# A change to a kernel

A Trainium2 kernel in Tile. Each change is traced through the code before it is run; then its result is given, and at the end why.

## The inputs

From the reference program:

~~~python
D_MODEL = 1024
BATCH = 1
SEQ = 512
DEPTH = 1
N_META = 16
CHUNK = 128
PAD_FRONT = CHUNK - N_META
D_MIX = D_MODEL
RET_HEADS = 4
RET_DK = D_MIX // 2 // RET_HEADS
RET_DV = D_MIX // 2 // RET_HEADS
MLSTM_HEADS = 4
MLSTM_DH = D_MIX // 2 // MLSTM_HEADS
CONV_K = 5
N_EXPERTS = 16
EC_CAPACITY = 2
D_FF = 128 * ((8 * D_MODEL // 3 + 127) // 128)
ROPE_BASE = 10000.0
EPS = 1e-6
NEG = -1e30
RET_QK = RET_HEADS * RET_DK
RET_V = RET_HEADS * RET_DV
ML_W = MLSTM_HEADS * MLSTM_DH
N_GATES = 4 * MLSTM_HEADS
PROJ_SIZES = (RET_QK, RET_QK, RET_V, RET_V, ML_W, ML_W, ML_W, ML_W, N_GATES)
PROJ_COLS = sum(PROJ_SIZES)
SPLIT_AT = tuple(int(s) for s in np.cumsum(PROJ_SIZES)[:-1])
kernel_name = 'hybrid_retention_mlstm_ec_block'
_drawn_inputs = setup_inputs
def setup_inputs(seed: int = 0) -> dict:
    key = jax.random.key(seed)
    ks = jax.random.split(key, 17)
    f32 = jnp.float32
    nrm = jax.random.normal
    x = nrm(ks[0], (BATCH, SEQ, D_MODEL), f32)
    meta_tokens = nrm(ks[1], (N_META, D_MODEL), f32)
    mix_norm_g = 1.0 + 0.05 * nrm(ks[2], (DEPTH, D_MODEL), f32)
    w_in = nrm(ks[3], (DEPTH, D_MODEL, PROJ_COLS), f32) * (D_MODEL ** -0.5)
    f_bias = jnp.tile(jnp.linspace(3.0, 6.0, MLSTM_HEADS, dtype=f32), 2)
    base_gates = jnp.concatenate([jnp.zeros((2 * MLSTM_HEADS,), f32), f_bias])
    b_gates = base_gates[None, :] + 0.1 * nrm(ks[4], (DEPTH, N_GATES), f32)
    conv_w = nrm(ks[5], (DEPTH, CONV_K, 2 * ML_W), f32) * (CONV_K ** -0.5)
    conv_b = 0.01 * nrm(ks[6], (DEPTH, 2 * ML_W), f32)
    scales = 5.0 + jnp.arange(RET_HEADS, dtype=f32)
    gamma_logit = jnp.log(2.0 ** scales - 1.0)
    ret_decay_logit = gamma_logit[None, None, :] + 0.05 * nrm(ks[7], (DEPTH, 2, RET_HEADS), f32)
    ret_gn_g = 1.0 + 0.05 * nrm(ks[8], (DEPTH, RET_V), f32)
    mlstm_gn_g = 1.0 + 0.05 * nrm(ks[9], (DEPTH, ML_W), f32)
    w_out = nrm(ks[10], (DEPTH, D_MIX, D_MODEL), f32) * (D_MIX ** -0.5)
    ffn_norm_g = 1.0 + 0.05 * nrm(ks[11], (DEPTH, D_MODEL), f32)
    w_router = nrm(ks[12], (DEPTH, D_MODEL, N_EXPERTS), f32) * (D_MODEL ** -0.5)
    w_gate = nrm(ks[13], (DEPTH, N_EXPERTS, D_MODEL, D_FF), f32) * (D_MODEL ** -0.5)
    w_up = nrm(ks[14], (DEPTH, N_EXPERTS, D_MODEL, D_FF), f32) * (D_MODEL ** -0.5)
    w_down = nrm(ks[15], (DEPTH, N_EXPERTS, D_FF, D_MODEL), f32) * (D_FF ** -0.5)
    final_norm_g = 1.0 + 0.05 * nrm(ks[16], (D_MODEL,), f32)
    return {'x': x, 'meta_tokens': meta_tokens, 'mix_norm_g': mix_norm_g, 'w_in': w_in,
            'b_gates': b_gates, 'conv_w': conv_w, 'conv_b': conv_b,
            'ret_decay_logit': ret_decay_logit, 'ret_gn_g': ret_gn_g, 'mlstm_gn_g': mlstm_gn_g,
            'w_out': w_out, 'ffn_norm_g': ffn_norm_g, 'w_router': w_router, 'w_gate': w_gate,
            'w_up': w_up, 'w_down': w_down, 'final_norm_g': final_norm_g}
def setup_inputs(seed=0):
    import zlib
    import numpy as np
    out = dict(_drawn_inputs(seed))
    spreads = {}
    factors = {'conv_b': 6.93, 'ret_gn_g': 2.959, 'mlstm_gn_g': 2.676, 'ffn_norm_g': 3.454}
    for name, (base, spread) in spreads.items():
        noise = np.random.default_rng([zlib.crc32(name.encode()), seed]).standard_normal(out[name].shape)
        drawn = base * np.exp(spread * noise) if base else spread * noise
        out[name] = jnp.asarray(drawn.astype(out[name].dtype))
    for name, factor in factors.items():
        out[name] = (out[name] * factor).astype(out[name].dtype)
    return out
~~~

## The kernel

This version passes the check below. Parts that the changes do not touch are left out, as marked.

~~~python
from contextlib import ExitStack
import concourse.bass as bass
import concourse.tile as tile
from concourse import mybir
from concourse._compat import with_exitstack
F32 = mybir.dt.float32
F32R = mybir.dt.float32r
I32 = mybir.dt.int32
U32 = mybir.dt.uint32
AF = mybir.ActivationFunctionType
ALU = mybir.AluOpType
AX = mybir.AxisListType
PSUM = bass.MemoryType.PSUM
DRAM = bass.MemoryType.DRAM
N = 528
NMETA = 16
D = 1024
KT = 8
H = 4
DH = 128
F = 2816
FT = 22
E = 16
CAP = 66
EPS = 1e-6
HALVES = ((0, 256), (256, 272))
TILES = ((0, 128), (128, 128), (256, 16), (272, 128), (400, 128))
OFF = 400
TW = 928
SLABS = 10
RB = 6
RT = 88
@with_exitstack
def block_kernel(ctx: ExitStack, tc: tile.TileContext, a, out):
    nc = tc.nc
    P = 128
    def bcast(ap, n, offset=0):
        return bass.AP(tensor=ap.tensor, offset=ap.offset + offset, ap=[[0, P], [1, n]])
    keep = ctx.enter_context(tc.tile_pool(name="keep", bufs=1))
    dram = ctx.enter_context(tc.tile_pool(name="scratch", bufs=1, space=DRAM))
    u_rows = dram.tile([N, D], F32, name="u_rows")
    h_rows = dram.tile([N, D], F32, name="h_rows")
    ident = keep.tile([P, P], F32, name="ident")
    nc.sync.dma_start(ident, a["ident"])
    eps_t = keep.tile([P, 1], F32, name="eps_t")
    nc.vector.memset(eps_t, EPS)
    idx_t = keep.tile([P, E], I32, name="idx_t")
    val_t = keep.tile([P, E], F32, name="val_t")
# ... lines 49 to 87 stand in the diff
    nc.vector.memset(pick[:, P - 1:P].bitcast(F32), 1.0)
    mhalf = cst.tile([P, 6], F32, name="mhalf")
    nc.gpsimd.memset(mhalf, -0.5)
    w2 = []
    for i in range(2):
        t2h = cst.tile([P, 272], F32R, name=f"w2h{i}")
        t2l = cst.tile([P, 272], F32R, name=f"w2l{i}")
        nc.gpsimd.memset(t2h.bitcast(F32), 0.0)
        nc.gpsimd.memset(t2l.bitcast(F32), 0.0)
        w2.append((t2h, t2l))
    w2n = [0]
    gbias = cst.tile([P, 1], F32, name="gbias")
    wg_raw = gk.tile([P, KT, 4, H], F32, name="wg_raw")
    nc.sync.dma_start(wg_raw.rearrange("p k g h -> p (k g h)"), a["w_in_g"])
    for g in range(4):
        nc.sync.dma_start(gbias[32 * g:32 * g + H], a["b_gates"][g * H:(g + 1) * H])
    conv_w = cst.tile([P, KT, 5], F32, name="conv_w")
    conv_b = cst.tile([P, KT], F32, name="conv_b")
    gn = cst.tile([P, KT], F32, name="gn")
    center = cst.tile([P, P], F32, name="center")
    center_r = cst.tile([P, P], F32R, name="center_r")
    lg = cst.tile([P, 2 * H], F32, name="lg")
    rstd = cst.tile([P, N], F32, name="rstd")
    ssq = cst.tile([P, 5], F32, name="ssq")
    nc.vector.memset(ssq, 1.0)
    rcol = cst.tile([P, 5], F32, name="rcol")
    for i in range(5):
        n = min(P, N - i * P)
        hr = gk.tile([P, D], F32, name="hrow", bufs=2)
# ... lines 117 to 123 stand in the diff
    nc.sync.dma_start(center, a["center"])
    nc.vector.tensor_copy(center_r, center)
    wg_h = gk.tile([P, KT, P], F32R, name="wg_h")
    wg_l = gk.tile([P, KT, P], F32R, name="wg_l")
    nc.gpsimd.memset(wg_h.bitcast(F32), 0.0)
    nc.gpsimd.memset(wg_l.bitcast(F32), 0.0)
    wgh4 = wg_h.rearrange("p k (g c) -> p k g c", g=4)[:, :, :, :H]
    wgl4 = wg_l.rearrange("p k (g c) -> p k g c", g=4)[:, :, :, :H]
    for g in range(4):
        nc.vector.tensor_copy(wgh4[:, :, g], wg_raw[:, :, g])
        nc.vector.tensor_sub(wgl4[:, :, g], wg_raw[:, :, g], wgh4[:, :, g])
    def project(ps, i, h, l):
        l0, ln = HALVES[i]
        for k in range(KT):
            wh = h[:, k * P:(k + 1) * P]
            wl = l[:, k * P:(k + 1) * P]
# ... lines 140 to 151 stand in the diff
    for i in range(4):
        nc.tensor.transpose(pt[:, i * P:(i + 1) * P], rcol[:, i:i + 1].to_broadcast([P, P]), ident)
    nc.vector.tensor_copy(rstd[:, :512], pt)
    pt = psum("acc")
    nc.tensor.transpose(pt[:, :16], rcol[:16, 4:5].to_broadcast([16, P]), ident[:16, :16])
    nc.vector.tensor_copy(rstd[:, 512:], pt[:, :16])
    for i, (l0, ln) in enumerate(HALVES):
        nc.vector.tensor_mul(pre[:, l0:l0 + ln], gps[i][:, :ln], rstd[:, l0:l0 + ln])
# ... lines 160 to 206 stand in the diff
        for t in range(len(TILES)):
            t0 = TILES[t][0]
# ... lines 209 to 257 stand in the diff
                t0 = TILES[t][0]
                o = ps[:, (t - lo) * DH:(t - lo + 1) * DH]
                if mat is ident:
                    nc.tensor.transpose(o, vT[:, t0:t0 + P], ident)
                else:
                    nc.tensor.matmul(o, vT[:, t0:t0 + P], mat, start=True, stop=True)
# ... lines 264 to 276 stand in the diff
                                    op0=ALU.mult, op1=ALU.add)
            for j in range(1, 5):
                nc.vector.scalar_tensor_tensor(acc, xq[:, j:j + N], conv_w[:, c, j:j + 1], acc,
                                               op0=ALU.mult, op1=ALU.add)
# ... lines 281 to 300 stand in the diff
                sl = slice(l0, l0 + ln)
                nc.vector.tensor_mul(t1[:, sl], ps[i][:, :ln], cosr[:, sl])
# ... lines 303 to 321 stand in the diff
            wl = wk.tile([P, 272], F32R, name="wt_l", bufs=3)
        else:
            wh, wl = w2[w2n[0] % 2]
            w2n[0] += 1
        tn = TILES[i][1]
        nc.scalar.activation(wh[:tn, :ln], wf[:tn, :ln], AF.Copy)
        nc.vector.tensor_sub(wl[:tn, :ln], wf[:tn, :ln], wh[:tn, :ln])
        return wh, wl
    def scores(p, i, l0, ln):
        s = psum("s")
        ks = slice(TILES[i][0], TILES[i][0] + P)
        (qh, ql), (kh, kl) = p["q"], p["k"]
        nc.tensor.matmul(s[:, :ln], kh[:, ks], qh[:, l0:l0 + ln], start=True, stop=False)
        nc.tensor.matmul(s[:, :ln], kh[:, ks], ql[:, l0:l0 + ln], start=False, stop=False)
        nc.tensor.matmul(s[:, :ln], kl[:, ks], qh[:, l0:l0 + ln], start=False, stop=True)
        return s
    def weigh(ps, p, i, w, ln, start, stop):
        vh, vl = p["v"]
        nc.tensor.matmul(ps[:, :ln], vh[:, i], w[0][:, :ln], start=start, stop=False)
        nc.tensor.matmul(ps[:, :ln], vl[:, i], w[0][:, :ln], start=False, stop=False)
        nc.tensor.matmul(ps[:, :ln], vh[:, i], w[1][:, :ln], start=False, stop=stop)
# ... lines 343 to 349 stand in the diff
            den = psum("acc")
            use = [[i for i, (t0, tn) in enumerate(TILES) if (t0 < l0 + ln if d == 0 else t0 + tn > l0)]
                   for d in range(2)]
            todo = [(i, d) for i in range(len(TILES)) for d in range(2) if i in use[d]]
            for i, (t0, tn) in enumerate(TILES):
                s = scores(p, i, l0, ln)
                for d in range(2):
                    if i not in use[d]:
                        continue
# ... lines 359 to 365 stand in the diff
                        nc.gpsimd.affine_select(ev, ev, pattern=[[sg, ln]], base=sg * (l0 - t0),
                                                channel_multiplier=-sg, compare_op=ALU.is_ge, fill=0.0)
                    nc.vector.tensor_mul(ev, s[:tn, :ln], ev)
                    w = weights_split(e, i, ln)
                    weigh(ps[d], p, i, w, ln, i == use[d][0], i == use[d][-1])
# ... lines 371 to 413 stand in the diff
            nc.sync.dma_start(sp, spread(vd))
            s2 = sp.rearrange("p r c -> p (r c)")
            nc.gpsimd.tensor_scalar(s2, s2, 1.0 / DH, EPS, op0=ALU.mult, op1=ALU.add)
            nc.gpsimd.tensor_tensor(s2, s2, mhalf[:RT], op=ALU.pow)
# ... lines 418 to 442 stand in the diff
                s = scores(p, i, l0, ln)
                e = wk.tile([P, 272], F32, name="e", bufs=3)
# ... lines 445 to 549 stand in the diff
        nc.vector.tensor_reduce(mx, lt, axis=AX.X, op=ALU.max)
        nc.vector.tensor_tensor(lt, lt, mx[:, :, None].to_broadcast([RT, RB, E]), op=ALU.subtract)
        nc.scalar.activation(lt, lt, AF.Exp)
        nc.vector.tensor_reduce(mx, lt, axis=AX.X, op=ALU.add)
        nc.vector.reciprocal(mx, mx)
        nc.vector.tensor_tensor(lt, lt, mx[:, :, None].to_broadcast([RT, RB, E]), op=ALU.mult)
        at = op.tile([E, N], F32, name="at", bufs=1)
        for hf in range(2):
            pa = pp.tile([P, 512], F32, name="s", bufs=2)
            for b in range(3):
                nc.tensor.transpose(pa[:E, b * RT:(b + 1) * RT], lt[:, 3 * hf + b], ident[:RT, :RT])
            nc.vector.tensor_copy(at[:, hf * 264:(hf + 1) * 264], pa[:E, :264])
        vi = op.tile([48, 72], F32, name="vi", bufs=1)
        nc.vector.memset(vi, 0.0)
        ix = op.tile([E, 72], U32, name="ix", bufs=1)
        for r in range(9):
            sl = slice(8 * r, 8 * r + 8)
            nc.vector.max(out=vi[0:E, sl], in_=at)
            nc.vector.max_index(out=ix[:, sl], in_max=vi[0:E, sl], in_values=at)
            if r < 8:
                nc.vector.match_replace(out=at, in_to_replace=vi[0:E, sl], in_values=at, imm_value=-1.0)
        nc.vector.tensor_copy(vi[32:48], ix)
        pv = pp.tile([P, 512], F32, name="s", bufs=2)
        nc.tensor.transpose(pv[:72, :48], vi, ident[:48, :48])
        nc.vector.tensor_copy(idx_t[:72], pv[:72, 32:48])
        nc.vector.tensor_copy(val_t[:72], pv[:72, 0:E])
        for b in range(RB):
            rows = op.tile([RT, D], F32, name="hr")
            ur = op.tile([RT, D], F32, name="ur")
            for hf in range(2):
                pr = pp.tile([P, 512], F32, name="pj", bufs=2)
                for j in range(4):
                    nc.tensor.transpose(pr[:RT, j * P:(j + 1) * P], hT[:, 4 * hf + j, b * RT:(b + 1) * RT], ident)
                cs = slice(hf * 512, (hf + 1) * 512)
# ... lines 584 to 588 left out
def experts(tc, a, bcast, ident, eps_t, idx_t, val_t, u_rows, h_rows, out):
    nc = tc.nc
    P = 128
    with ExitStack() as ctx:
        sl = ctx.enter_context(tc.tile_pool(name="slabs", bufs=SLABS))
# ... lines 594 to 597 left out
        ps = ctx.enter_context(tc.tile_pool(name="eps", bufs=8, space=PSUM))
        def bank():
            return ps.tile([P, 512], F32, name="bank")
# ... lines 601 to 615 left out
            xh = ex.tile([P, KT, CAP], F32R, name="x_h")
            xl = ex.tile([P, KT, CAP], F32R, name="x_l")
# ... lines 618 to 625 left out
        def wide(w, e, x):
            src = w[e].rearrange("(p k) f -> p k f", k=KT)
# ... lines 628 to 639 left out
        def gate(e, x):
# ... lines 641 to 661 left out
        def down(e, hT):
            src = a["w_down"][e].rearrange("(p r) d -> p (r d)", r=FT)
# ... lines 664 to 686 left out
        for e in range(E):
# ... lines 688 to 690 left out
            hT = hidden(hid)
# ... lines 692 to 708 left out
def _layout(inputs):
# ... lines 710 to 715 left out
    h = np.concatenate([arr("meta_tokens"), arr("x")[0]], axis=0)
    w_in = arr("w_in")[0]
    def feat(c0):
        return w_in[:, c0:c0 + DH].reshape(KT, DH, DH).transpose(1, 0, 2).reshape(DH, KT * DH)
    cols = []
    for b in (2048, 0):
        for hd in range(H):
            cols += [b + c0 + hd * DH for c0 in (0, 512, 1024, 1536)]
    pos = np.arange(N, dtype=f32)
    inv = (f32(10000.0) ** (-np.arange(64, dtype=f32) / f32(64))).astype(f32)
    ang = inv[:, None] * pos[None, :]
    cos, sin = np.cos(ang).astype(f32), np.sin(ang).astype(f32)
    d = np.arange(TW)[None, :] - np.arange(DH)[:, None] - OFF
    parts = lambda v: c(v.reshape(KT, DH).T)
    return {
        "hT": c(h.T).reshape(KT, DH, N),
        "w_in_f": np.stack([feat(x) for x in cols]),
        "h": h,
        "w_in_g": c(w_in[:, 4096:].reshape(KT, DH, 16).transpose(1, 0, 2).reshape(DH, KT * 16)),
        "mix_norm_g": parts(arr("mix_norm_g")[0]),
        "b_gates": c(arr("b_gates")[0].reshape(16, 1)),
        "conv_w": c(arr("conv_w")[0].reshape(5, KT, DH).transpose(2, 1, 0)),
        "conv_b": parts(arr("conv_b")[0]),
        "ret_decay_logit": c(arr("ret_decay_logit")[0].reshape(1, 2 * H)),
        "gn": parts(np.concatenate([arr("ret_gn_g")[0], arr("mlstm_gn_g")[0]])),
        "w_out": c(arr("w_out")[0].reshape(KT, DH, KT, DH).transpose(2, 1, 0, 3).reshape(KT, DH, KT * DH)),
        "ffn_norm_gT": parts(arr("ffn_norm_g")[0]),
        "ffn_norm_g": c(arr("ffn_norm_g")),
        "final_norm_g": c(arr("final_norm_g").reshape(1, D)),
        "w_router": c(arr("w_router")[0].reshape(KT, DH, E).transpose(1, 0, 2)),
        "w_gate": c(arr("w_gate")[0]),
        "w_up": c(arr("w_up")[0]),
        "w_down": c(arr("w_down")[0]),
        "ident": np.eye(DH, dtype=f32),
# ... lines 750 to 757 stand in the diff
    from concourse.bass_utils import run_bass_kernel_spmd
    arrays = _layout(inputs)
    nc = bacc.Bacc("TRN2", target_bir_lowering=False, num_devices=1)
    aps = {n: nc.dram_tensor("in_" + n, v.shape, mybir.dt.from_np(v.dtype), kind="ExternalInput").ap()
           for n, v in arrays.items()}
    out = nc.dram_tensor("out_0", (N - NMETA, D), F32, kind="ExternalOutput").ap()
    with tile.TileContext(nc) as tc:
        block_kernel(tc, aps, out)
    r = run_bass_kernel_spmd(nc, [{"in_" + n: v for n, v in arrays.items()}], core_ids=[0])
    return r.results[0]["out_0"].reshape(1, N - NMETA, D)
~~~

## The check

Each version is built for the chip and then run in the instruction-level simulator with its race detector on. The run must end, and the outputs must be finite and agree with the reference within bounds. A version can fail by a data race, a semaphore race, a deadlock, NaN or inf, wrong values, a read of memory that it has not written, or a refusal by the build. The simulator fills memory that was never written with NaN and refuses most reads of bytes that still belong to an earlier tile. Tile gives a tile its slot at its first write; tiles of one tag take their slots in the order in which the code first writes them, while other ready work may be reordered; a deadlock over slots is found when the kernel is built.

## Change 1, to the kernel above

~~~diff
--- before.py
+++ after.py
@@ -49,39 +49,51 @@
     mixer(tc, a, bcast, ident, eps_t, idx_t, val_t, u_rows, h_rows)
     experts(tc, a, bcast, ident, eps_t, idx_t, val_t, u_rows, h_rows, out)
 def mixer(tc, a, bcast, ident, eps_t, idx_t, val_t, u_rows, h_rows):
-    nc = tc.nc
-    P = 128
     with ExitStack() as ctx:
         tc.swap_default_side()
-        yp = ctx.enter_context(tc.tile_pool(name="yp", bufs=1))
+        mp = ctx.enter_context(tc.tile_pool(name="mp", bufs=1))
+        wp = ctx.enter_context(tc.tile_pool(name="wp", bufs=3))
         tc.swap_default_side()
         pp = ctx.enter_context(tc.tile_pool(name="pp", bufs=1, space=PSUM))
         dr = ctx.enter_context(tc.tile_pool(name="rows", bufs=1, space=DRAM))
-        y_h = yp.tile([P, KT, N], F32R, name="y_h")
-        y_l = yp.tile([P, KT, N], F32R, name="y_l")
         with ExitStack() as mctx:
-            token_mixer(tc, mctx, a, bcast, ident, eps_t, pp, dr, y_h, y_l)
-        out_and_route(tc, a, bcast, ident, eps_t, yp, pp, y_h, y_l, idx_t, val_t, u_rows, h_rows)
-def token_mixer(tc, ctx, a, bcast, ident, eps_t, pp, dr, y_h, y_l):
+            rest = token_mixer(tc, mctx, a, bcast, ident, eps_t, mp, wp, pp, dr)
+        route(tc, a, bcast, ident, eps_t, mp, pp, rest, idx_t, val_t, u_rows, h_rows)
+def weave(slow, fast, ratio, hooks=()):
+    hooks = dict(hooks)
+    n = 0
+    for _ in slow:
+        if n in hooks:
+            hooks.pop(n)()
+        n += 1
+        for _ in range(ratio):
+            if next(fast, None) is None:
+                break
+    for h in sorted(hooks):
+        hooks[h]()
+    for _ in fast:
+        pass
+def token_mixer(tc, ctx, a, bcast, ident, eps_t, mp, wp, pp, dr):
     nc = tc.nc
     P = 128
     cst = ctx.enter_context(tc.tile_pool(name="cst", bufs=1))
-    wp = ctx.enter_context(tc.tile_pool(name="wp", bufs=2))
     early = ExitStack()
     gk = early.enter_context(tc.tile_pool(name="early", bufs=1))
     def psum(tag):
         return pp.tile([P, 512], F32, name=tag, bufs={"pj": 2, "s": 2, "acc": 4}[tag])
-    x_h = cst.tile([P, KT, N], F32R, name="x_h")
-    x_l = cst.tile([P, KT, N], F32R, name="x_l")
+    y_h = mp.tile([P, KT, N], F32R, name="y_h")
+    y_l = mp.tile([P, KT, N], F32R, name="y_l")
+    x_h = mp.tile([P, KT, N], F32R, name="big0")
+    x_l = mp.tile([P, KT, N], F32R, name="big1")
     g_mix = cst.tile([P, KT], F32, name="g_mix")
     nc.sync.dma_start(g_mix, a["mix_norm_g"])
     for k in range(KT):
-        xk = gk.tile([P, N], F32, name="xk", bufs=3)
+        xk = gk.tile([P, N], F32, name="xk", bufs=6)
         nc.sync.dma_start(xk, a["hT"][k])
         nc.scalar.activation(x_h[:, k], xk, AF.Copy, scale=g_mix[:, k:k + 1])
         nc.vector.scalar_tensor_tensor(x_l[:, k], xk, g_mix[:, k:k + 1], x_h[:, k],
                                        op0=ALU.mult, op1=ALU.subtract)
-    ones_f = cst.tile([P, P], F32, name="ones_f")
+    ones_f = mp.tile([P, P], F32, name="ones_f")
     nc.vector.memset(ones_f, 1.0)
     pick = cst.tile([P, 2 * P - 1], F32R, name="pick")
     nc.vector.memset(pick.bitcast(F32), 0.0)
@@ -117,7 +129,6 @@
         nc.sync.dma_start(hr[:n], a["h"][i * P:i * P + n])
         junk = gk.tile([P, D], F32, name="junk")
         nc.scalar.activation(junk[:n], hr[:n], AF.Square, accum_out=ssq[:n, i:i + 1])
-    nc.sync.dma_start(lg, bcast(a["ret_decay_logit"], 2 * H))
     nc.sync.dma_start(conv_w, a["conv_w"])
     nc.sync.dma_start(conv_b, a["conv_b"])
     nc.sync.dma_start(gn, a["gn"])
@@ -140,12 +151,14 @@
             nc.tensor.matmul(ps[:, :ln], wh, x_h[:, k, l0:l0 + ln], start=(k == 0), stop=False)
             nc.tensor.matmul(ps[:, :ln], wh, x_l[:, k, l0:l0 + ln], start=False, stop=False)
             nc.tensor.matmul(ps[:, :ln], wl, x_h[:, k, l0:l0 + ln], start=False, stop=(k == KT - 1))
+            yield 1
     pre = gk.tile([P, N], F32, name="pre")
     wgh = wg_h.rearrange("p k c -> p (k c)")
     wgl = wg_l.rearrange("p k c -> p (k c)")
     gps = [psum("acc") for _ in HALVES]
     for i in range(2):
-        project(gps[i], i, wgh, wgl)
+        for _ in project(gps[i], i, wgh, wgl):
+            pass
     nc.gpsimd.tensor_scalar(rcol, ssq, 1.0 / D, EPS, op0=ALU.mult, op1=ALU.add)
     nc.gpsimd.tensor_tensor(rcol, rcol, mhalf[:, :5], op=ALU.pow)
     pt = psum("acc")
@@ -160,47 +173,42 @@
     nmb_d = dr.tile([2, H, N], F32, name="nmb_d")
     thr_d = dr.tile([2, H, N], F32, name="thr_d")
     gcol = cst.tile([P, len(TILES), 36], F32, name="gcol")
-    def log1p_exp(e, u, t):
-        nc.scalar.activation(t, u, AF.Ln)
-        nc.vector.scalar_tensor_tensor(u, u, 1.0, e, op0=ALU.subtract, op1=ALU.subtract)
-        nc.vector.tensor_sub(u, u, t)
     def gate_rows():
         ones_r = gk.tile([36, N], F32, name="ones_r")
         nc.gpsimd.memset(ones_r, 1.0)
         li = gk.tile([36, N], F32, name="li")
-        fx = gk.tile([36, N], F32, name="fx")
         nc.gpsimd.memset(li, 0.0)
+        w = N + 2 * H
+        fx = gk.tile([P, w], F32, name="fx")
         nc.gpsimd.memset(fx, 0.0)
-        ea = gk.tile([36, N], F32, name="ea")
-        ua = gk.tile([36, N], F32, name="ua")
-        la = gk.tile([36, N], F32, name="la")
-        eg = gk.tile([P, 2 * H], F32, name="eg")
-        ug = gk.tile([P, 2 * H], F32, name="ug")
-        tg = gk.tile([P, 2 * H], F32, name="tg")
-        nc.scalar.activation(fx[0:H], pre[64:68], AF.Identity, bias=gbias[64:68])
-        nc.scalar.activation(fx[32:36], pre[96:100, ::-1], AF.Identity, bias=gbias[96:100])
+        nc.sync.dma_start(fx[:, N:], bcast(a["ret_decay_logit"], 2 * H))
+        ea = gk.tile([P, w], F32, name="ea")
+        ua = gk.tile([P, w], F32, name="ua")
+        la = gk.tile([P, w], F32, name="la")
+        nc.scalar.activation(fx[0:H, :N], pre[64:68], AF.Identity, bias=gbias[64:68])
+        nc.scalar.activation(fx[32:36, :N], pre[96:100, ::-1], AF.Identity, bias=gbias[96:100])
+        nc.scalar.activation(ea, fx, AF.Abs)
+        nc.scalar.activation(ea, ea, AF.Exp, scale=-1.0)
+        nc.vector.tensor_scalar(ua, ea, 1.0, None, op0=ALU.add)
+        nc.scalar.activation(la, ua, AF.Ln)
         nc.scalar.activation(li[0:H], pre[0:H], AF.Identity, bias=gbias[0:H])
         nc.scalar.activation(li[32:36], pre[32:36, ::-1], AF.Identity, bias=gbias[32:36])
-        nc.scalar.activation(ea, fx, AF.Abs)
-        nc.scalar.activation(eg, lg, AF.Abs)
-        nc.scalar.activation(ea, ea, AF.Exp, scale=-1.0)
-        nc.scalar.activation(eg, eg, AF.Exp, scale=-1.0)
-        nc.vector.tensor_scalar(ua, ea, 1.0, None, op0=ALU.add)
-        nc.vector.tensor_scalar(ug, eg, 1.0, None, op0=ALU.add)
-        log1p_exp(ea, ua, la)
-        log1p_exp(eg, ug, tg)
-        nc.vector.scalar_tensor_tensor(lg, lg, 0.0, ug, op0=ALU.min, op1=ALU.add)
+        nc.vector.scalar_tensor_tensor(ua, ua, 1.0, ea, op0=ALU.subtract, op1=ALU.subtract)
+        nc.vector.tensor_sub(ua, ua, la)
         nc.vector.scalar_tensor_tensor(fx, fx, 0.0, ua, op0=ALU.min, op1=ALU.add)
+        nc.vector.tensor_copy(lg[:, :H], fx[:, N:N + H])
+        nc.vector.tensor_scalar(lg[:, H:], fx[:, N + H:], -1.0, None, op0=ALU.mult)
         bc = gk.tile([36, N], F32, name="bc")
-        nc.vector.tensor_tensor_scan(bc, ones_r, fx, 0.0, ALU.mult, ALU.add)
+        mx = gk.tile([36, N], F32, name="mx")
+        nc.vector.tensor_tensor_scan(bc, ones_r, fx[:36, :N], 0.0, ALU.mult, ALU.add)
         nc.vector.tensor_sub(li, li, bc)
-        nc.vector.tensor_tensor_scan(ea, ones_r, li, 0.0, ALU.mult, ALU.max)
+        nc.vector.tensor_tensor_scan(mx, ones_r, li, 0.0, ALU.mult, ALU.max)
         nat = gk.tile([36, 3, N], F32, name="nat")
         nc.gpsimd.memset(nat, 0.0)
         def natural(s, src, sc):
             nc.vector.tensor_scalar(nat[0:H, s], src[0:H], sc, None, op0=ALU.mult)
             nc.vector.tensor_scalar(nat[32:36, s], src[32:36, ::-1], sc, None, op0=ALU.mult)
-        natural(0, ea, -1.0)
+        natural(0, mx, -1.0)
         natural(1, li, 1.0)
         for d in range(2):
             nc.sync.dma_start(nmb_d[d], nat[32 * d:32 * d + H, 0])
@@ -209,49 +217,55 @@
             pt = psum("acc")
             nc.tensor.transpose(pt[:, :36], nat[:, 1, t0:t0 + P], ident[:36, :36])
             nc.vector.tensor_copy(gcol[:, t], pt[:, :36])
-        nc.vector.tensor_add(bc, bc, ea)
+        nc.vector.tensor_add(bc, bc, mx)
         nc.scalar.activation(bc, bc, AF.Exp, scale=-1.0)
         natural(2, bc, 1.0)
         for d in range(2):
             nc.sync.dma_start(thr_d[d], nat[32 * d:32 * d + H, 2])
+        nc.sync.dma_start(thr, thr_d.rearrange("d h (p c) -> p (d h) c", c=6))
+    thr = cst.tile([RT, 2 * H, 6], F32, name="thr")
     gate_rows()
     early.close()
     wk = ctx.enter_context(tc.tile_pool(name="wk", bufs=2, reuse_waits="tile"))
     cosr = cst.tile([P, N], F32, name="cosr")
     sinr = cst.tile([P, N], F32, name="sinr")
-    nc.sync.dma_start(cosr, a["cos"])
-    nc.sync.dma_start(sinr, a["sin"])
-    dpos = cst.tile([P, TW], F32, name="dpos")
-    dneg = cst.tile([P, TW], F32, name="dneg")
-    nc.sync.dma_start(dpos, a["dpos"])
-    nc.sync.dma_start(dneg, a["dneg"])
-    def feature(j):
-        t = wp.tile([P, KT * P], F32, name="w_raw", bufs=3)
-        nc.gpsimd.dma_start(t, a["w_in_f"][j])
+    dtab = cst.tile([P, TW], F32, name="dtab")
+    def load_tables():
+        nc.sync.dma_start(cosr, a["cos"])
+        nc.sync.dma_start(sinr, a["sin"])
+        nc.sync.dma_start(dtab, a["dtab"])
+        nc.gpsimd.tensor_mul(cosr, cosr, rstd)
+        nc.gpsimd.tensor_mul(sinr, sinr, rstd)
+    def piece(src):
+        t = wp.tile([P, KT * P], F32, name="w_raw", bufs=2)
+        nc.scalar.dma_start(t, src)
         h = wp.tile([P, KT * P], F32R, name="w_h")
         l = wp.tile([P, KT * P], F32R, name="w_l")
         nc.scalar.activation(h, t, AF.Copy)
         nc.gpsimd.tensor_sub(l, t, h)
-        ps = [psum("pj") for _ in HALVES]
+        return h, l
+    def feature(j, ps):
+        h, l = piece(a["w_in_f"][j])
         for i in range(2):
-            project(ps[i], i, h, l)
-        return ps
-    def scaled(j, name, bufs=2, pad=0):
-        ps = feature(j)
-        t = wk.tile([P, N + 2 * pad], F32, name=name, bufs=bufs)
+            ps.append(psum("pj"))
+            yield from project(ps[i], i, h, l)
+    def scaled(j, t, pad=0):
+        ps = []
+        yield from feature(j, ps)
         for i, (l0, ln) in enumerate(HALVES):
             nc.vector.tensor_mul(t[:, pad + l0:pad + l0 + ln], ps[i][:, :ln], rstd[:, l0:l0 + ln])
-        return t
     def halves(fp, scale, tag):
         h = wk.tile([P, N], F32R, name=tag + "_h")
         l = wk.tile([P, N], F32R, name=tag + "_l")
         nc.vector.tensor_scalar(h, fp, scale, None, op0=ALU.mult)
         nc.vector.scalar_tensor_tensor(l, fp, scale, h, op0=ALU.mult, op1=ALU.subtract)
         return h, l
-    def values(j, mat):
-        vT = scaled(j, "vT", 1)
+    def values(j, mat, p):
+        vT = wk.tile([P, N], F32, name="vT", bufs=1)
+        yield from scaled(j, vT)
         vh = wk.tile([P, len(TILES), DH], F32R, name="v_h")
         vl = wk.tile([P, len(TILES), DH], F32R, name="v_l")
+        p["v"] = vh, vl
         for lo, hi in ((0, 3), (3, 5)):
             ps = psum("s")
             for t in range(lo, hi):
@@ -264,13 +278,17 @@
             v = ps[:, :(hi - lo) * DH].rearrange("p (t c) -> p t c", c=DH)
             nc.scalar.activation(vh[:, lo:hi], v, AF.Copy)
             nc.vector.tensor_sub(vl[:, lo:hi], v, vh[:, lo:hi])
-        return vh, vl
-    def mlstm_project(hd):
-        qk = []
+            yield 1
+    def mlstm_project(p, hd):
+        nmb = wk.tile([P, 2, N], F32, name="nmb")
+        nc.sync.dma_start(nmb, bass.AP(tensor=nmb_d.tensor, offset=nmb_d[0, hd].offset,
+                                       ap=[[0, P], [H * N, 2], [1, N]]))
+        p["nmb"] = nmb
         for s in range(2):
-            xq = scaled(4 * hd + s, "xq", 2, 2)
+            xq = wk.tile([P, N + 4], F32, name="xq")
             nc.gpsimd.memset(xq[:, 0:2], 0.0)
             nc.gpsimd.memset(xq[:, N + 2:N + 4], 0.0)
+            yield from scaled(4 * hd + s, xq, 2)
             c = s * H + hd
             acc = wk.tile([P, N], F32, name="acc")
             nc.vector.tensor_scalar(acc, xq[:, 0:N], conv_w[:, c, 0:1], conv_b[:, c:c + 1],
@@ -281,20 +299,17 @@
             th = xq[:, :N]
             nc.scalar.activation(th, acc, AF.Tanh, scale=0.5)
             nc.vector.scalar_tensor_tensor(acc, th, 1.0, acc, op0=ALU.add, op1=ALU.mult)
-            qk.append(halves(acc, 0.5 * DH ** -0.5 if s == 0 else 0.5, "q" if s == 0 else "k"))
-        v = values(4 * hd + 2, ident)
-        gate = scaled(4 * hd + 3, "gate", 3)
+            p["qk"[s]] = halves(acc, 0.5 * DH ** -0.5 if s == 0 else 0.5, "qk"[s])
+        yield from values(4 * hd + 2, ident, p)
+        gate = wk.tile([P, N], F32, name="gate", bufs=3)
+        yield from scaled(4 * hd + 3, gate)
         nc.scalar.activation(gate, gate, AF.Tanh, scale=0.5)
-        nmb = []
-        for d in range(2):
-            t = wk.tile([P, N], F32, name=f"nmb{d}")
-            nc.sync.dma_start(t, bcast(nmb_d[d, hd:hd + 1], N))
-            nmb.append(t)
-        return dict(q=qk[0], k=qk[1], v=v, gate=gate, nmb=nmb)
-    def retention_project(hd):
-        qk = []
+        p["gate"] = gate
+    def retention_project(p, hd):
+        dec = wk.tile([P, TW], F32, name="dec", bufs=1)
         for s in range(2):
-            ps = feature(16 + 4 * hd + s)
+            ps = []
+            yield from feature(16 + 4 * hd + s, ps)
             t1 = wk.tile([P, N], F32, name="xq")
             t2 = wk.tile([P, N], F32, name="acc")
             for i, (l0, ln) in enumerate(HALVES):
@@ -303,19 +318,20 @@
                 nc.vector.tensor_mul(t2[0:64, sl], ps[i][64:128, :ln], sinr[64:128, sl])
                 nc.vector.tensor_mul(t2[64:128, sl], ps[i][0:64, :ln], sinr[0:64, sl])
             nc.gpsimd.tensor_add(t1, t1, t2)
-            qk.append(halves(t1, DH ** -0.5 if s == 0 else 1.0, "q" if s == 0 else "k"))
-        v = values(16 + 4 * hd + 2, center)
-        gate = scaled(16 + 4 * hd + 3, "gate", 3)
+            p["qk"[s]] = halves(t1, DH ** -0.5 if s == 0 else 1.0, "qk"[s])
+        yield from values(16 + 4 * hd + 2, center, p)
+        gate = wk.tile([P, N], F32, name="gate", bufs=3)
+        yield from scaled(16 + 4 * hd + 3, gate)
         th = wk.tile([P, N], F32, name="acc")
         nc.scalar.activation(th, gate, AF.Tanh, scale=0.5)
         nc.vector.scalar_tensor_tensor(gate, th, 1.0, gate, op0=ALU.add, op1=ALU.mult)
-        dec = wk.tile([P, TW], F32, name="dec", bufs=1)
-        nc.gpsimd.tensor_scalar(dec, dneg, lg[:, H + hd:H + hd + 1], None, op0=ALU.mult)
-        nc.vector.scalar_tensor_tensor(dec, dpos, lg[:, hd:hd + 1], dec, op0=ALU.mult, op1=ALU.add)
+        p["gate"] = gate
+        nc.gpsimd.tensor_scalar(dec, dtab, lg[:, H + hd:H + hd + 1], None, op0=ALU.mult)
+        nc.vector.scalar_tensor_tensor(dec, dtab, lg[:, hd:hd + 1], dec, op0=ALU.mult, op1=ALU.min)
         nc.scalar.activation(dec, dec, AF.Exp)
         nc.gpsimd.affine_select(dec, dec, pattern=[[1, TW]], base=-OFF, channel_multiplier=-1,
                                 compare_op=ALU.not_equal, fill=2.0)
-        return dict(q=qk[0], k=qk[1], v=v, gate=gate, dec=dec)
+        p["dec"] = dec
     def weights_split(wf, i, ln):
         if TILES[i][1] == P:
             wh = wk.tile([P, 272], F32R, name="wt_h", bufs=3)
@@ -343,7 +359,7 @@
     def spread(ap2):
         return ap2.rearrange("r (p c) -> p r c", c=6)
     def mlstm_attend(p, hd):
-        num = [wk.tile([P, N], F32, name=f"num{d}") for d in range(2)]
+        num = []
         drow = wk.tile([2, N], F32, name="drow", bufs=1)
         for l0, ln in HALVES:
             ps = [psum("acc") for _ in range(2)]
@@ -359,7 +375,7 @@
                     full = (t0 + tn - 1 <= l0) if d == 0 else (t0 >= l0 + ln - 1)
                     e = wk.tile([P, 272], F32, name="e", bufs=3)
                     ev = e[:tn, :ln]
-                    nc.scalar.activation(ev, p["nmb"][d][:tn, l0:l0 + ln], AF.Exp,
+                    nc.scalar.activation(ev, p["nmb"][:tn, d, l0:l0 + ln], AF.Exp,
                                          bias=gcol[:tn, i, 32 * d + hd:32 * d + hd + 1])
                     if not full:
                         sg = 1 if d == 0 else -1
@@ -371,43 +387,44 @@
                     pk = pick[:, P - 1 - d:2 * P - 1 - d]
                     nc.tensor.matmul(den[:, :ln], pk, w[0][:, :ln], start=(i, d) == todo[0], stop=False)
                     nc.tensor.matmul(den[:, :ln], pk, w[1][:, :ln], start=False, stop=(i, d) == todo[-1])
+                    yield 1
             nc.scalar.activation(drow[:, l0:l0 + ln], den[:2, :ln], AF.Abs)
             for d in range(2):
+                if l0 == 0:
+                    num.append(wk.tile([P, N], F32, name="num", bufs=4))
                 nc.scalar.activation(num[d][:, l0:l0 + ln], ps[d][:, :ln], AF.Copy)
         dd = dr.tile([2, N], F32, name="den_d", bufs=2)
         nc.sync.dma_start(dd, drow)
-        sp = wk.tile([RT, 2, 2, 6], F32, name="sp")
-        nc.sync.dma_start(sp[:, 0], spread(dd))
-        nc.sync.dma_start(sp[:, 1], spread(thr_d[:, hd]))
-        nc.vector.tensor_tensor(sp[:, 0], sp[:, 0], sp[:, 1], op=ALU.max)
-        nc.vector.tensor_scalar(sp[:, 0], sp[:, 0], 2.0, None, op0=ALU.mult)
-        nc.vector.reciprocal(sp[:, 1], sp[:, 0])
+        sp = wk.tile([RT, 2, 6], F32, name="sp")
+        nc.sync.dma_start(sp, spread(dd))
+        nc.vector.tensor_tensor(sp, sp, thr[:, hd::H], op=ALU.max)
+        nc.vector.tensor_scalar(sp, sp, 2.0, None, op0=ALU.mult)
+        nc.vector.reciprocal(sp, sp)
         rd = dr.tile([2, N], F32, name="rden_d", bufs=2)
-        nc.sync.dma_start(spread(rd), sp[:, 1])
+        nc.sync.dma_start(spread(rd), sp)
         p["num"] = num
-        p["rb"] = []
-        for d in range(2):
-            rb = wk.tile([P, N], F32, name="rb", bufs=3)
-            nc.sync.dma_start(rb, bcast(rd[d:d + 1], N))
-            p["rb"].append(rb)
-    def variance(p, k, ps, direct):
-        sq = wk.tile([P, N], F32, name="sqv", bufs=1)
-        z = wk.tile([P, N], F32, name="z", bufs=3)
-        for i, (l0, ln) in enumerate(HALVES):
-            nc.scalar.activation(sq[:, l0:l0 + ln], ps[i][:, :ln], AF.Square)
-            nc.scalar.activation(z[:, l0:l0 + ln], ps[i][:, :ln], AF.Copy, scale=gn[:, k:k + 1])
-        var = [psum("acc") for _ in HALVES]
-        for i, (l0, ln) in enumerate(HALVES):
-            nc.tensor.matmul(var[i][:, :ln], ones_f, sq[:, l0:l0 + ln], start=True, stop=True)
-        rb = wk.tile([P, N], F32, name="rb", bufs=3)
+        rb = wk.tile([P, 2, N], F32, name="rb2", bufs=1)
+        nc.sync.dma_start(rb, bass.AP(tensor=rd.tensor, offset=rd.offset, ap=[[0, P], [N, 2], [1, N]]))
+        p["rb"] = rb
+    def variance(p, k, ps, i, direct, z):
+        l0, ln = HALVES[i]
+        if i == 0:
+            p["sq"] = wk.tile([P, N], F32, name="sqv", bufs=1)
+            p["vrow"] = wk.tile([1, N], F32, name="vrow", bufs=1)
+            p["rb"] = wk.tile([P, N], F32, name="rb")
+            p["z"] = z
+        sq, vrow, rb = p["sq"], p["vrow"], p["rb"]
+        h = slice(l0, l0 + ln)
+        nc.scalar.activation(sq[:, h], ps[:, :ln], AF.Square)
+        var = psum("acc")
+        nc.tensor.matmul(var[:, :ln], ones_f, sq[:, h], start=True, stop=True)
         if direct:
-            for i, (l0, ln) in enumerate(HALVES):
-                nc.scalar.activation(rb[:, l0:l0 + ln], var[i][:, :ln], AF.Sqrt, scale=1.0 / DH, bias=eps_t)
-                nc.vector.reciprocal(rb[:, l0:l0 + ln], rb[:, l0:l0 + ln])
+            nc.scalar.activation(rb[:, h], var[:, :ln], AF.Sqrt, scale=1.0 / DH, bias=eps_t)
+            nc.vector.reciprocal(rb[:, h], rb[:, h])
         else:
-            vrow = wk.tile([1, N], F32, name="vrow", bufs=1)
-            for i, (l0, ln) in enumerate(HALVES):
-                nc.scalar.activation(vrow[:, l0:l0 + ln], var[i][:1, :ln], AF.Copy)
+            nc.scalar.activation(vrow[:, h], var[:1, :ln], AF.Copy)
+        nc.scalar.activation(z[:, h], ps[:, :ln], AF.Copy, scale=gn[:, k:k + 1])
+        if i == 1 and not direct:
             vd = dr.tile([1, N], F32, name="var_d", bufs=2)
             nc.sync.dma_start(vd, vrow)
             sp = wk.tile([RT, 1, 6], F32, name="spv")
@@ -418,25 +435,22 @@
             rd = dr.tile([1, N], F32, name="rstd_d", bufs=2)
             nc.sync.dma_start(spread(rd), sp)
             nc.sync.dma_start(rb, bcast(rd, N))
-        p["z"] = z
-        p["rb"] = rb
     def mlstm_norm(p, hd):
         n0, n1 = p["num"]
-        nc.vector.tensor_mul(n0, n0, p["rb"][0])
-        nc.gpsimd.tensor_mul(n1, n1, p["rb"][1])
+        nc.vector.tensor_mul(n0, n0, p["rb"][:, 0])
+        nc.gpsimd.tensor_mul(n1, n1, p["rb"][:, 1])
         nc.vector.tensor_add(n0, n0, n1)
         nc.vector.scalar_tensor_tensor(n0, p["gate"], 1.0, n0, op0=ALU.add, op1=ALU.mult)
         nh, nl = y_h[:, H + hd], y_l[:, H + hd]
         nc.vector.tensor_copy(nh, n0)
         nc.gpsimd.tensor_sub(nl, n0, nh)
-        ps = [psum("acc") for _ in HALVES]
         for i, (l0, ln) in enumerate(HALVES):
-            nc.tensor.matmul(ps[i][:, :ln], center_r, nh[:, l0:l0 + ln], start=True, stop=False)
-            nc.tensor.matmul(ps[i][:, :ln], center_r, nl[:, l0:l0 + ln], start=False, stop=True)
-        variance(p, H + hd, ps, False)
+            ps = psum("acc")
+            nc.tensor.matmul(ps[:, :ln], center_r, nh[:, l0:l0 + ln], start=True, stop=False)
+            nc.tensor.matmul(ps[:, :ln], center_r, nl[:, l0:l0 + ln], start=False, stop=True)
+            variance(p, H + hd, ps, i, False, n0)
     def retention_attend(p, hd):
-        out = []
-        for l0, ln in HALVES:
+        for h, (l0, ln) in enumerate(HALVES):
             ps = psum("acc")
             for i, (t0, tn) in enumerate(TILES):
                 o = l0 - t0 + OFF
@@ -445,105 +459,128 @@
                 nc.vector.tensor_mul(e[:tn, :ln], s[:tn, :ln], p["dec"][:tn, o:o + ln])
                 w = weights_split(e, i, ln)
                 weigh(ps, p, i, w, ln, i == 0, i == len(TILES) - 1)
-            out.append(ps)
-        variance(p, hd, out, hd == H - 1)
-    def finish(p, k):
-        z = p["z"]
+                yield 1
+            if h == 0:
+                z = wk.tile([P, N], F32, name="num", bufs=4)
+            variance(p, hd, ps, h, hd >= H - 2, z)
+            if hd == H - 1:
+                finish(p, hd, h)
+    def finish(p, k, half=None):
+        sl = slice(0, N) if half is None else slice(HALVES[half][0], HALVES[half][0] + HALVES[half][1])
+        z = p["z"][:, sl]
         if k < H:
-            nc.vector.scalar_tensor_tensor(z, z, 0.5, p["rb"], op0=ALU.mult, op1=ALU.mult)
-            nc.vector.tensor_mul(z, z, p["gate"])
+            nc.vector.scalar_tensor_tensor(z, z, 0.5, p["rb"][:, sl], op0=ALU.mult, op1=ALU.mult)
+            nc.vector.tensor_mul(z, z, p["gate"][:, sl])
         else:
-            nc.vector.tensor_mul(z, z, p["rb"])
-        nc.scalar.activation(y_h[:, k], z, AF.Copy)
-        nc.vector.tensor_sub(y_l[:, k], z, y_h[:, k])
+            nc.vector.tensor_mul(z, z, p["rb"][:, sl])
+        nc.scalar.activation(y_h[:, k, sl], z, AF.Copy)
+        nc.vector.tensor_sub(y_l[:, k, sl], z, y_h[:, k, sl])
     units = [("m", hd) for hd in range(H)] + [("r", hd) for hd in range(H)]
-    st = []
+    st = [dict() for _ in units]
     def prj(u):
         kind, hd = units[u]
-        if u == H:
-            nc.gpsimd.tensor_mul(cosr, cosr, rstd)
-            nc.gpsimd.tensor_mul(sinr, sinr, rstd)
-        st.append(mlstm_project(hd) if kind == "m" else retention_project(hd))
+        return mlstm_project(st[u], hd) if kind == "m" else retention_project(st[u], hd)
     def att(u):
         kind, hd = units[u]
-        if kind == "m":
-            mlstm_attend(st[u], hd)
-        else:
-            retention_attend(st[u], hd)
+        return mlstm_attend(st[u], hd) if kind == "m" else retention_attend(st[u], hd)
     def fin(u):
         kind, hd = units[u]
         finish(st[u], hd if kind == "r" else H + hd)
+    wr = mp.tile([P, KT, E], F32, name="wr")
+    g_ffn = mp.tile([P, KT], F32, name="g_ffn")
+    wo = {}
+    def out_matmul(dt, ks, i):
+        l0, ln = HALVES[i]
+        ps = psum("pj")
+        for j, k in enumerate(ks):
+            h = wo[dt][0][:, k * P:(k + 1) * P]
+            l = wo[dt][1][:, k * P:(k + 1) * P]
+            nc.tensor.matmul(ps[:, :ln], h, y_h[:, k, l0:l0 + ln], start=(j == 0), stop=False)
+            nc.tensor.matmul(ps[:, :ln], h, y_l[:, k, l0:l0 + ln], start=False, stop=False)
+            nc.tensor.matmul(ps[:, :ln], l, y_h[:, k, l0:l0 + ln], start=False, stop=(j == len(ks) - 1))
+            yield ps
+    def out_project():
+        hT = mp.tile([P, KT, N], F32, name="big0")
+        wl7 = mp.tile([P, KT, 2, P], F32R, name="big1")
+        order = (4, 5, 6, 7, 0, 1, 2)
+        for dt in range(KT):
+            wo[dt] = piece(a["w_out"][dt])
+            xT = wk.tile([P, N], F32, name="acc")
+            nc.sync.dma_start(xT, a["hT"][dt])
+            for c in range(2):
+                eng = nc.gpsimd if c else nc.vector
+                eng.tensor_copy(wl7[:, dt, c], wo[dt][c][:, 3 * P:4 * P])
+            for i, (l0, ln) in enumerate(HALVES):
+                for ps in out_matmul(dt, order, i):
+                    yield 1
+                nc.vector.tensor_add(hT[:, dt, l0:l0 + ln], ps[:, :ln], xT[:, l0:l0 + ln])
+        st.append((hT, wl7))
+    for _ in prj(0):
+        pass
     n = len(units)
-    prj(0)
     for u in range(n):
+        hooks = {}
+        if u == 2:
+            hooks[0] = load_tables
+        if u >= 1 and units[u - 1][0] == "m":
+            hooks[3] = lambda v=u - 1: mlstm_norm(st[v], units[v][1])
+        if u >= 2 and units[u - 2][0] == "m":
+            hooks[1] = lambda v=u - 2: fin(v)
+        if u >= 1 and units[u - 1][0] == "r":
+            hooks[0 if u == n - 1 else 3] = lambda v=u - 1: fin(v)
         if u + 1 < n:
-            prj(u + 1)
-        att(u)
-        if u >= 1 and units[u - 1][0] == "m":
-            mlstm_norm(st[u - 1], units[u - 1][1])
-        if u >= 2:
-            fin(u - 2)
-    fin(n - 2)
-    fin(n - 1)
-def out_and_route(tc, a, bcast, ident, eps_t, yp, pp, y_h, y_l, idx_t, val_t, u_rows, h_rows):
+            weave(att(u), prj(u + 1), 5 if units[u][0] == "m" else 6, hooks)
+        else:
+            nc.sync.dma_start(wr, a["w_router"])
+            nc.sync.dma_start(g_ffn, a["ffn_norm_gT"])
+            for k in range(KT):
+                nc.gpsimd.tensor_scalar(wr[:, k], wr[:, k], g_ffn[:, k:k + 1], None, op0=ALU.mult)
+            weave(att(u), out_project(), 6, hooks)
+    hT, wl7 = st[-1]
+    lgp = [psum("acc") for _ in HALVES]
+    sacc = wk.tile([P, N], F32, name="xq")
+    for dt in range(KT):
+        sq = wk.tile([P, N], F32, name="acc")
+        for i, (l0, ln) in enumerate(HALVES):
+            sl = slice(l0, l0 + ln)
+            ps = psum("pj")
+            nc.tensor.matmul(ps[:, :ln], wl7[:, dt, 0], y_h[:, 3, sl], start=True, stop=False)
+            nc.tensor.matmul(ps[:, :ln], wl7[:, dt, 0], y_l[:, 3, sl], start=False, stop=False)
+            nc.tensor.matmul(ps[:, :ln], wl7[:, dt, 1], y_h[:, 3, sl], start=False, stop=True)
+            nc.vector.tensor_add(hT[:, dt, sl], ps[:, :ln], hT[:, dt, sl])
+            nc.tensor.matmul(lgp[i][:E, :ln], wr[:, dt], hT[:, dt, sl], start=(dt == 0), stop=(dt == KT - 1))
+        if dt == 0:
+            nc.scalar.activation(sacc[:, :N], hT[:, dt], AF.Square)
+        else:
+            nc.scalar.activation(sq, hT[:, dt], AF.Square)
+            nc.vector.tensor_add(sacc[:, :N], sacc[:, :N], sq)
+    ls = mp.tile([48, N], F32, name="ls")
+    nc.gpsimd.memset(ls, 0.0)
+    for i, (l0, ln) in enumerate(HALVES):
+        ssp = psum("s")
+        nc.tensor.matmul(ssp[:, :ln], ones_f, sacc[:, l0:l0 + ln], start=True, stop=True)
+        nc.vector.tensor_copy(ls[0:E, l0:l0 + ln], lgp[i][:E, :ln])
+        nc.scalar.activation(ls[32:48, l0:l0 + ln], ssp[:E, :ln], AF.Copy)
+    return hT, ls
+def route(tc, a, bcast, ident, eps_t, mp, pp, rest, idx_t, val_t, u_rows, h_rows):
     nc = tc.nc
     P = 128
+    hT, ls = rest
     with ExitStack() as ctx:
         tc.swap_default_side()
         op = ctx.enter_context(tc.tile_pool(name="op", bufs=2))
         tc.swap_default_side()
-        ones = op.tile([P, P], F32, name="ones", bufs=1)
-        nc.vector.memset(ones, 1.0)
-        g_ffn = op.tile([P, KT], F32, name="g_ffn", bufs=1)
-        nc.sync.dma_start(g_ffn, a["ffn_norm_gT"])
-        wr = op.tile([P, KT, P], F32, name="wr", bufs=1)
-        nc.gpsimd.memset(wr, 0.0)
-        wr0 = op.tile([P, KT, E], F32, name="wr0", bufs=1)
-        nc.sync.dma_start(wr0, a["w_router"])
-        for k in range(KT):
-            nc.gpsimd.tensor_scalar(wr[:, k, :E], wr0[:, k], g_ffn[:, k:k + 1], None, op0=ALU.mult)
         g_row = op.tile([P, D], F32, name="g_row", bufs=1)
-        nc.sync.dma_start(g_row, bcast(a["ffn_norm_g"], D))
-        hT = op.tile([P, KT, N], F32, name="hT2", bufs=1)
-        order = (4, 5, 6, 7, 0, 1, 2, 3)
-        lg = [pp.tile([P, 512], F32, name="acc", bufs=4) for _ in HALVES]
-        ss = [pp.tile([P, 512], F32, name="acc", bufs=4) for _ in HALVES]
-        for dt in range(KT):
-            raw = op.tile([P, KT * P], F32, name="wo_raw", bufs=3)
-            nc.sync.dma_start(raw, a["w_out"][dt])
-            xT = op.tile([P, N], F32, name="xT")
-            nc.sync.dma_start(xT, a["hT"][dt])
-            wh = op.tile([P, KT * P], F32R, name="wo_h")
-            wl = op.tile([P, KT * P], F32R, name="wo_l")
-            nc.scalar.activation(wh, raw, AF.Copy)
-            nc.gpsimd.tensor_sub(wl, raw, wh)
-            sq = op.tile([P, N], F32, name="sq2")
-            for i, (l0, ln) in enumerate(HALVES):
-                ps = pp.tile([P, 512], F32, name="pj", bufs=2)
-                for j, k in enumerate(order):
-                    h = wh[:, k * P:(k + 1) * P]
-                    l = wl[:, k * P:(k + 1) * P]
-                    nc.tensor.matmul(ps[:, :ln], h, y_h[:, k, l0:l0 + ln], start=(j == 0), stop=False)
-                    nc.tensor.matmul(ps[:, :ln], h, y_l[:, k, l0:l0 + ln], start=False, stop=False)
-                    nc.tensor.matmul(ps[:, :ln], l, y_h[:, k, l0:l0 + ln], start=False, stop=(j == KT - 1))
-                nc.vector.tensor_add(hT[:, dt, l0:l0 + ln], ps[:, :ln], xT[:, l0:l0 + ln])
-                nc.scalar.activation(sq[:, l0:l0 + ln], hT[:, dt, l0:l0 + ln], AF.Square)
-                nc.tensor.matmul(lg[i][:, :ln], wr[:, dt], hT[:, dt, l0:l0 + ln],
-                                 start=(dt == 0), stop=(dt == KT - 1))
-                nc.tensor.matmul(ss[i][:, :ln], ones, sq[:, l0:l0 + ln],
-                                 start=(dt == 0), stop=(dt == KT - 1))
-        ls = op.tile([48, N], F32, name="ls", bufs=1)
-        nc.vector.memset(ls, 0.0)
-        for i, (l0, ln) in enumerate(HALVES):
-            nc.vector.tensor_copy(ls[0:E, l0:l0 + ln], lg[i][:E, :ln])
-            nc.scalar.activation(ls[32:48, l0:l0 + ln], ss[i][:E, :ln], AF.Copy)
+        nc.gpsimd.dma_start(g_row, bcast(a["ffn_norm_g"], D))
+        mh = op.tile([RT, RB], F32, name="mh", bufs=1)
+        nc.gpsimd.memset(mh, -0.5)
         pt = pp.tile([P, 512], F32, name="s", bufs=2)
         for b in range(RB):
             nc.tensor.transpose(pt[:RT, b * 48:(b + 1) * 48], ls[:, b * RT:(b + 1) * RT], ident[:48, :48])
         ptv = pt[:RT, :RB * 48].rearrange("p (b c) -> p b c", c=48)
         rc = op.tile([RT, RB], F32, name="rc", bufs=1)
-        nc.scalar.activation(rc, ptv[:, :, 32], AF.Sqrt, scale=1.0 / D, bias=eps_t[:RT])
-        nc.vector.reciprocal(rc, rc)
+        nc.vector.tensor_scalar(rc, ptv[:, :, 32], 1.0 / D, EPS, op0=ALU.mult, op1=ALU.add)
+        nc.gpsimd.tensor_tensor(rc, rc, mh, op=ALU.pow)
         lt = op.tile([RT, RB, E], F32, name="lt", bufs=1)
         nc.vector.tensor_tensor(lt, ptv[:, :, 0:E], rc[:, :, None].to_broadcast([RT, RB, E]), op=ALU.mult)
         mx = op.tile([RT, RB], F32, name="mx", bufs=1)
@@ -750,8 +787,7 @@
         "center": (np.eye(DH) - 1.0 / DH).astype(f32),
         "cos": np.concatenate([cos, cos]),
         "sin": np.concatenate([sin, -sin]),
-        "dpos": np.maximum(d, 0).astype(f32),
-        "dneg": np.maximum(-d, 0).astype(f32),
+        "dtab": d.astype(f32),
     }
 def kernel(**inputs):
     import concourse.bacc as bacc
~~~

### Trace

1. The hunks in order.
 - `mixer`: pools `mp` and `wp` (bufs 3) go on the swapped side; `weave` steps two generators.
 - `token_mixer` head: y, x (tags `big0`, `big1`) and `ones_f` move to `mp`; `xk` gets 6 buffers.
 - `project` yields.
 - `gate_rows`: decay logits ride in columns 528..535 of `fx`; `mx` replaces `ea` as scan output; `thr` is loaded once.
 - Tables: `dtab` replaces `dpos`/`dneg`. Weights load through `piece`.
 - Projections become generators filling `p`; `nmb` is one tile.
 - Attention yields; `num` has 4 slots; `rb2`, `sp` and `variance` are per half or reshaped.
 - Schedule: hooks. The out projection is woven into the last attention, with channel 3 added afterwards.
 - `route`: `rc` uses pow.

2. Space, in bytes per partition with 32-byte rounding.
 - `keep` 672.
 - `cst`: 32+1024+32+4352+32+160+32+32+512+512+32+2112+32+32+736+192+2112+2112+3712 = 17,792.
 - `wk`: v 10,240; vT 2112; q and k 16,896; xq 4288; acc 4224; gate 6336; nmb 8448; dec 3712; wt 6528; e 3264; num 8448; drow 2112; sp 128; rb2 4224; sqv 2112; vrow 2112; rb 4224; spv 64 = 89,472.
 - `mp`: 4·16,896+512+512+32+2112 = 70,752. `wp`: 8192+12,288+12,288 = 32,768.
 - The total is 211,456. The Trainium skill's SBUF page gives about 208 KiB usable, 212,992. The same sum for the version before is about 212,512, so the demand falls. `early` needs about 59 KiB where `wk` later needs 87.

3. Gates. `fx` is [128, 536]: memset, then the DMA to columns 528.., then rows 0..3 and 32..35 of `[:N]`. Every byte is written before `Abs`. For x = 0, u = 2 and the result is -ln 2, finite. `ua` becomes (u-1-e)-ln u, then min(x,0)+ua, as before. `lg[:, :H]` takes the forward value and `lg[:, H:]` the negated backward one. Does `min` keep the decay? At d = 5, d·lg is negative and d·(-lgb) positive, so min gives 5·lgf. At d = -5, d·lgf is positive and d·(-lgb) = 5·lgb is negative. At d = 0 the `affine_select` fills 2.0. Equal to the old sum.

4. `thr`: is the name bound when `gate_rows` runs? `thr = cst.tile(...)` stands before `gate_rows()`. The DMA shape is [88, 8, 6], with d and h mergeable since the d step is 4·528. `thr[:, hd::H]` at hd = 3 selects 3 and 7, the two directions of head 3, matching `sp` [88, 2, 6]. `nmb`'s AP steps 2112 over d and 1 over n from `nmb_d[0, hd]`, the intended rows. `rd.tensor` and `rd.offset` on a DRAM tile are the attributes `bcast(rd, N)` already used.

5. Weave trips. mLSTM attention yields 7 for half 0 (two tiles forward, five backward) and 8 for half 1, so 15. A projection has four features of 16 yields plus 2 in `values`: 66. At ratio 5, 75 calls exhaust it inside the loop. Retention attention has 10 yields and ratio 6, so 60 calls; the tail runs in `for _ in fast`. Does `dec`, with one buffer, get rewritten too early? In `prj(5)` its write comes after the 66th yield, so it is emitted after all reads by `att(4)`. `prj(4)` is emitted during `att(3)`, which has no `dec`. Closed.

6. Hooks. u=1: norm 0 at 3. u=2: tables at 0, fin 0 at 1, norm 1 at 3. u=4: fin 2 at 1, norm 3 at 3. u=5: fin 3 at 1, fin 4 at 3. u=6: fin 5 at 3. u=7: fin 6 at 0. No key is hit twice, and unit 7 finishes per half. `cosr` is first needed by `prj(4)` during `att(3)`, after the load at u=2.

7. Slots of `num`: `att(0)` takes two and `att(1)` two more; `att(2)` asks only after half 0, seven yields in, while fin 0 at n=1 has emitted the last use of unit 0's n0. Retention takes one per unit. `rb`: norm 1 asks at n=3 of `att(2)`, after fin 0; norm 3 and `att(4)` hold two until fin 3 and fin 4 in `att(5)`, whose own request comes at its end. `rb2` is read in norm before the attention that overwrites it ends. `mlstm_norm` reads `p["rb"]` before `variance` replaces it.

8. PSUM `acc`, four banks. At the norm hook in `att(1)`, `ps[0]`, `ps[1]` and `den` hold three; norm's `ps` takes the fourth. `var` then needs a fifth while `ps` is still to be read by the `z` copy, which the code places after the `vrow` copy of `var`. Is that a cycle? In code order on ScalarE it would be: `vrow` waits for `var`, `var` for a bank, the bank for `z`. But `z` depends on `ps`, and on n0's earlier readers, not on `var`. Tile may reorder ready work, while first writes within a tag keep order. So `z` can issue after `Square`, the bank frees, `var` starts. Of PSUM tiles, the attention's remaining matmuls of half 0 need only new `s` ones and also remain ready. No data cycle exists; some risk remains in the scheduler.

9. Does `z` into n0 destroy an operand? Columns of half 0 of n0 were read by the copy to `nh` and the subtraction to `nl`; the centring matmuls of half 1 read `nh` and `nl`. Tile orders the write after those reads. `vrow` is created but never written for retention heads 2 and 3; it takes no slot, and no printed line reads it there.

10. Out projection. hT reuses `big0`, and x_h's last reader is `prj(7)`, emitted within `att(6)`'s weave. wl7 reuses `big1` (8192 bytes within 16,896). The order 4,5,6,7,0,1,2 reads channels completed by fin 6, which hook 0 emits before the first `next(fast)`. Channel 3 is written by the two `finish` calls and read only in the later loop; wl7 slot c holds columns 3P:4P of h or l, so h·y_h + h·y_l + l·y_h is complete. The `start` and `stop` flags span 21 matmuls, then 3, each in its own `pj` bank. Per the PSUM page, `first_mm` clears only its own bank and quadrants, so woven groups in other banks keep their sums.

11. Router. `wr[:, dt]` is [128, 16], and out `lgp[i][:E]` has 16 rows, one bank per half, accumulated over eight dt. `sacc` sums squares over dt, and `ones_f` sums partitions; equal in value to the old accumulation. `ls` is zeroed on GpSimd before rows 0..15 and 32..47 are filled. In `route`, VectorE reads PSUM into `rc` and GpSimd applies pow to SBUF tiles only, respecting the ban on GpSimd in PSUM. hT and ls sit in `mp`, still open.

12. Weighing: no wrong index, unwritten read or overflow was found. The riskiest new access is the fifth `acc` bank in step 8, closed by `nc.scalar.activation(z[:, h], ps[:, :ln], AF.Copy, ...)` not depending on `var`. The forecast is a pass, with a slot deadlock as the main alternative.

Verdict before the run: it passes the check (chance of passing: 77 in 100).

### Result

The version passed the check.

## Why change 1 passed

A near version deadlocked:

~~~text
DeadlockException: Deadlock detected!
Tile sqv_3058 (needed by I-3061, InstActivation from kernel.py::418) is waiting for a slot of tag 'sqv' (without tag= or offset=, a tile's tag is its name) of pool 'wk' (bufs=1); all of that tag's slots are held by sqv_3027.
Tile dec_3320 (needed by I-3737, InstTensorScalarPtr from kernel.py::329) is waiting for a slot of tag 'dec' (without tag= or offset=, a tile's tag is its name) of pool 'wk' (bufs=1); all of that tag's slots are held by dec_2853.
[cut]
~~~

From that version to this one:

~~~diff
--- before.py
+++ after.py
@@ -524,9 +524,9 @@
             hooks[0] = load_tables
         if u >= 1 and units[u - 1][0] == "m":
-            hooks[5] = lambda v=u - 1: mlstm_norm(st[v], units[v][1])
+            hooks[3] = lambda v=u - 1: mlstm_norm(st[v], units[v][1])
         if u >= 2 and units[u - 2][0] == "m":
             hooks[1] = lambda v=u - 2: fin(v)
         if u >= 1 and units[u - 1][0] == "r":
-            hooks[0 if u == n - 1 else 5] = lambda v=u - 1: fin(v)
+            hooks[0 if u == n - 1 else 3] = lambda v=u - 1: fin(v)
         if u + 1 < n:
             weave(att(u), prj(u + 1), 5 if units[u][0] == "m" else 6, hooks)
~~~

The tightest place is `sqv` in `wk`, with `bufs=1`. `variance` writes it half by half, so the slot stays held from the half-0 `AF.Square` write until the half-1 `var` matmul.

`retention_attend` yields five times per half. A hook at 5 therefore runs after the half-0 `variance` and the first tile of half 1. In unit 4 that hook is `mlstm_norm` of unit 3, whose `variance` wants `sqv` while unit 4 holds it.

Unit 4's release needs its half-1 `var`, an `acc` tile that the code writes after the norm's `var`. The norm's `var` in turn needs the refused `sqv`. First writes of one tag follow code order, a rule stated under the check, so the circle closes.

The message names `sqv_3058` waiting for `sqv_3027`. `dec_3320` waiting for `dec_2853` is likely unit 6 waiting for unit 5's stalled attention: `prj(5)` calls its `dec` tile early in `att(4)`, shortly before unit 4's `sqv_3027`. The link through `acc` is likely, since the message is cut.

With `hooks[3] = lambda v=u - 1: mlstm_norm(st[v], units[v][1])` the norm's two halves come before unit 4's half-0 `variance`, so the two uses do not interleave. In units 1 to 3 the attention calls no `variance`; only unit 4 meets this. Moving `fin` from 5 to 3 allocates nothing.

On a chip. No chip run of this version is shown, and a pass in the simulator leaves that open.

The trace in hindsight. The forecast was right, but its reasons omit the deciding risk: steps 6 and 7 place the hooks and check `num`, `rb` and `rb2`, yet leave out `sqv` and `vrow`, the one-slot tags that `variance` holds across both halves. Step 6 does give the fact that matters, norm 3 at 3 in unit 4, without comparing 3 with the five yields of a half. Step 8 made the fifth `acc` bank the main risk; the build passing settles that doubt for this schedule, and that the space fits. One figure is off: in step 2 the printed tiles of `early` sum to 59,136 bytes, about 58 KiB and not 59, and nothing rests on it. Step 8 leaned on a guess about how far the scheduler reorders.

To carry over. When a generator is woven with hooks that call a helper it also calls, count its yields to see whether a hook lands between the helper's first and last use of a one-slot tag, and check the code order of the PSUM tag both need.
